# A change to a kernel

A Trainium2 kernel in raw Bass. Each change is traced through the code before it is run; then its result is given, and at the end why.

## The inputs

From the reference program:

~~~python
D_MODEL = 1024
BATCH = 1
SEQ = 2048
DEPTH = 2
CHUNK = 64
D_MIX = D_MODEL
N_GROUPS = 4
GROUP_W = D_MIX // N_GROUPS
HEAD_DIM = 64
N_HEADS_G = GROUP_W // HEAD_DIM
FOX_BLOCK = 128
SWA_WINDOW = 128
SWA_CHUNKS = SWA_WINDOW // CHUNK
SWA_KV_HEADS = 2
KV_W = SWA_KV_HEADS * HEAD_DIM
RWKV_LORA = 64
RWKV_PRE = 3 * GROUP_W + 2 * RWKV_LORA
CONV_WIDTH = 3
ROPE_THETA = 10000.0
EPS = 1e-6
RWKV_LN_EPS = 64e-5
IN_COLS = (GROUP_W, GROUP_W, GROUP_W, N_HEADS_G, GROUP_W,
           RWKV_PRE, GROUP_W,
           GROUP_W, KV_W, KV_W, GROUP_W,
           GROUP_W, GROUP_W, GROUP_W, GROUP_W)
D_IN = 3 * GROUP_W + N_HEADS_G + GROUP_W + RWKV_PRE + GROUP_W + GROUP_W + 2 * KV_W + GROUP_W + 4 * GROUP_W
kernel_name = "hybrid_fox_rwkv7_swa_shortconv_trunk"
_drawn_inputs = setup_inputs
def setup_inputs(seed: int = 0) -> dict:
    key = jax.random.key(seed)
    ks = jax.random.split(key, 24)
    f32 = jnp.float32
    L = DEPTH
    def nrm(k, shape, scale):
        return jax.random.normal(k, shape, f32) * scale
    return {
        "x": nrm(ks[0], (BATCH, SEQ, D_MODEL), 1.0),
        "norm_g": 1.0 + nrm(ks[1], (L, D_MODEL), 0.02),
        "w_in": nrm(ks[2], (L, D_MODEL, D_IN), D_MODEL ** -0.5),
        "fox_b_f": 2.0 + nrm(ks[3], (L, N_HEADS_G), 0.5),
        "fox_q_norm": 1.0 + nrm(ks[4], (L, HEAD_DIM), 0.02),
        "fox_k_norm": 1.0 + nrm(ks[5], (L, HEAD_DIM), 0.02),
        "rwkv_mu": jax.random.uniform(ks[6], (L, RWKV_PRE), f32),
        "rwkv_w0": -3.0 + nrm(ks[7], (L, GROUP_W), 0.5),
        "rwkv_w_up": nrm(ks[8], (L, RWKV_LORA, GROUP_W), 0.1 * RWKV_LORA ** -0.5),
        "rwkv_a0": nrm(ks[9], (L, GROUP_W), 0.1),
        "rwkv_a_up": nrm(ks[10], (L, RWKV_LORA, GROUP_W), 0.5 * RWKV_LORA ** -0.5),
        "rwkv_k_k": 0.85 + nrm(ks[11], (L, GROUP_W), 0.05),
        "rwkv_k_a": 1.0 + nrm(ks[12], (L, GROUP_W), 0.05),
        "rwkv_r_k": nrm(ks[13], (L, N_HEADS_G, HEAD_DIM), 0.1),
        "rwkv_ln_g": 1.0 + nrm(ks[14], (L, GROUP_W), 0.02),
        "rwkv_ln_b": nrm(ks[15], (L, GROUP_W), 0.02),
        "swa_sinks": nrm(ks[16], (L, N_HEADS_G), 0.5),
        "swa_q_norm": 1.0 + nrm(ks[17], (L, HEAD_DIM), 0.02),
        "swa_k_norm": 1.0 + nrm(ks[18], (L, HEAD_DIM), 0.02),
        "conv_w": nrm(ks[19], (L, CONV_WIDTH, GROUP_W), CONV_WIDTH ** -0.5),
        "w_out": nrm(ks[20], (L, D_MIX, D_MODEL), D_MIX ** -0.5),
    }
def setup_inputs(seed=0):
    import zlib
    import numpy as np
    out = dict(_drawn_inputs(seed))
    spreads = {}
    factors = {'fox_q_norm': 8.0,
     'fox_k_norm': 8.0,
     'rwkv_w_up': 8.0,
     'rwkv_a0': 3.029,
     'rwkv_k_k': 4.39,
     'rwkv_ln_g': 7.222,
     'rwkv_ln_b': 6.724,
     'swa_sinks': 8.0,
     'swa_q_norm': 8.0,
     'swa_k_norm': 8.0}
    for name, (base, spread) in spreads.items():
        noise = np.random.default_rng([zlib.crc32(name.encode()), seed]).standard_normal(out[name].shape)
        drawn = base * np.exp(spread * noise) if base else spread * noise
        out[name] = __import__('jax').numpy.asarray(drawn.astype(out[name].dtype))
    for name, factor in factors.items():
        out[name] = (out[name] * factor).astype(out[name].dtype)
    return out
~~~

## The kernel

This version passes the check below. Parts that the changes do not touch are left out, as marked.

~~~python
import concourse.bass as bass
from concourse import mybir
from contextlib import ExitStack
import numpy as np
F32 = mybir.dt.float32
F32R = mybir.dt.float32r
BF16 = mybir.dt.bfloat16
ALU = mybir.AluOpType
ACT = mybir.ActivationFunctionType
AX = mybir.AxisListType
L, T, DM = 2, 2048, 1024
GW, HD, NH = 256, 64, 4
DIN = 3972
KC = DM // 128
TB = 512
NB = T // TB
NT = T // 128
PAD = 64
CH = 64
R_FQ, R_FK, R_FV, R_FF, R_FG = 0, 256, 512, 768, 772
R_PRE, R_RG, R_SQ, R_SK, R_SV, R_SG = 1028, 1924, 2180, 2436, 2564, 2692
# ... lines 22 to 29 left out
class Phase:
# ... lines 31 to 41 left out
    def sem(self, n):
        self.sems.append(self.nc.alloc_semaphore(f"{self.name}_{n}"))
# ... lines 44 to 47 left out
class Projector:
    def __init__(self, P, nc, l, w_in, h_hi, h_lo, projT):
# ... lines 50 to 55 left out
        self.raw_in, self.raw_free, self.whi_rdy = P.sem("raw_in"), P.sem("raw_free"), P.sem("whi_rdy")
# ... lines 57 to 64 left out
    def act_load(self, act, r, m=128):
        act.wait_ge(self.raw_free, 1)
        act.sem_inc(self.raw_free, -1)
        act.dma_start(self.raw[:, :, 0:m], self.wl[:, bass.ds(r, m)].rearrange("(k p) c -> p k c", p=128)).then_inc(self.raw_in, 16)
    def act_split(self, act, q, m=128):
        act.wait_ge(self.raw_in, 16)
        act.sem_inc(self.raw_in, -16)
# ... lines 72 to 112 left out
def phase_project(nc, l, x, w_in, par, consts, projT, h_hi, h_lo):
    with ExitStack() as ctx:
# ... lines 115 to 117 left out
        NX, NG, BT = 4, 3, TB // 128
# ... lines 119 to 132 left out
        def tiles(eng, body):
# ... lines 134 to 139 left out
        def _(sp):
# ... lines 141 to 163 left out
            tiles(sp, body)
# ... lines 165 to 169 left out
        def _(act):
# ... lines 171 to 199 left out
            tiles(act, body)
        @block.gpsimd
        def _(pool):
# ... lines 203 to 210 left out
            tiles(pool, lambda row, q, follows: J.pool_weights(pool, q))
        @block.tensor
        def _(pe):
# ... lines 214 to 236 left out
            tiles(pe, body)
        @block.vector
        def _(v):
# ... lines 240 to 262 left out
            tiles(v, body)
PREP_FILL = (("th", 16), ("lora", 24), ("ssk", 20), ("bs", 36))
SCAN_FILL = (("tok", 7), ("p2", 5), ("s3", 5), ("s4", 4), ("s5", 5), ("s6", 5), ("s7", 6), ("s8", 5), ("s9", 6), ("wz", 6), ("g", 8), ("c0", 10), ("c1", 22), ("y", 2))
assert sum(n for _, n in PREP_FILL) == sum(n for _, n in SCAN_FILL) == 3 * KC * NB
def units_done(plan, stage):
    unit, before = 3 * KC, 0
# ... lines 269 to 272 left out
def phase_rwkv_prep(nc, l, projT, par, lora, consts, rw, pend, w_in, h_hi, h_lo):
    with ExitStack() as ctx:
# ... lines 275 to 289 left out
        names = ("c_in", "half_rdy", "xs_rdy", "v_rdy", "v_st", "th_rdy", "lora_rdy", "t_rdy", "cum_rdy", "exp_rdy", "sqk_rdy", "ssk_rdy", "mx_rdy", "nrm_rdy", "rk_rdy", "bs_rdy", "out_rdy", "out_st", "pend_st")
# ... lines 291 to 303 left out
        def _(sp):
# ... lines 305 to 314 left out
            def body(i, q, row, follows):
                if follows is not None:
                    load(i + 1, 1 - q)
                sp.wait_ge(s["v_rdy"], 1)
                sp.sem_inc(s["v_rdy"], -1)
# ... lines 320 to 337 left out
        def _(v):
# ... lines 339 to 347 left out
            def body(i, q, row, follows):
# ... lines 349 to 359 left out
                ins.then_inc(s["v_rdy"], 1)
# ... lines 361 to 402 left out
        def _(act):
# ... lines 404 to 409 left out
            def body(i, q, row, follows):
# ... lines 411 to 437 left out
                evac("bs")
# ... lines 439 to 446 left out
        def _(pe):
            M = nc.tensor.matmul
            pe.wait_ge(s["c_in"], 64)
            def body(i, q, row, follows):
                tile = J.pe_tile(pe, q)
                def fill(stage):
                    for _ in range(dict(PREP_FILL)[stage]):
# ... lines 454 to 474 left out
                fill("bs")
            units(pe, body)
def phase_rwkv_scan(nc, l, rw, pend, consts, masks, mixT, w_in, projT, h_hi, h_lo):
    with ExitStack() as ctx:
# ... lines 479 to 511 left out
        def tiles(eng, body):
# ... lines 513 to 515 left out
        def _(sp):
# ... lines 517 to 530 left out
            def store(t, row, e):
                for b in range(NB):
                    if b == NB - 1:
                        take(sp, s["y_a"])
                        sp.dma_start(mixT[GW:2 * GW, bass.ds(t * 128, 128)].rearrange("(k p) t -> p k t", p=128), yst[:]).then_inc(s["y_st"], 16)
                    J.sp_store(sp, row, b)
            load(0, 0)
            for t in range(NT):
                if t + 1 < NT:
                    load(t + 1, (t + 1) % 2)
                store(t, R_RG + 128 * t, t % 2)
# ... lines 542 to 545 left out
        def _(pool):
            tiles(pool, lambda t, row, e: J.pool_weights(pool, e))
        @block.tensor
        def _(pe):
# ... lines 550 to 563 left out
            def body(t, row, e):
                tile = J.pe_tile(pe, e)
                def fill(stage):
                    for _ in range(dict(SCAN_FILL)[stage]):
# ... lines 568 to 616 left out
                for c, rdy, done, f in ((0, "s2_d", "s_m", "c0"), (1, "s_d", "s2_m", "c1")):
# ... lines 618 to 627 left out
                    ins.then_inc(s[done], 1)
# ... lines 629 to 634 left out
            tiles(pe, body)
        @block.vector
        def _(v):
# ... lines 638 to 700 left out
            tiles(v, body)
# ... lines 702 to 767 left out
def phase_head_norm(nc, l, projT, par, consts, rope, fa):
    with ExitStack() as ctx:
        P = Phase(nc, ctx, f"hn{l}")
        tiles = [(r * 128, False) for r in range(4)] + [(R_SQ + r * 128, True) for r in range(3)]
        NX, NR = len(tiles), 2 * len(tiles)
        steps = [(4, False), (0, False), (4, True), (5, False), (1, False), (5, True), (6, False), (2, False), (6, True), (3, False)]
        stores = [j for j, turn in steps if turn or not tiles[j][1]]
        pars, gsc = P.sb("pars", [128, NPAR]), P.sb("gsc", [128, NX])
        gather, spread = P.sb("gather", [128, NX, NR]), P.sb("spread", [NR, NX, 128])
# ... lines 777 to 780 left out
        rs, sw = P.sb("rs", [NR, T]), P.sb("sw", [128, T])
        f, g, one, F4 = P.sb("f", [4, T]), P.sb("g", [4, T]), P.sb("one", [4, T]), P.sb("F4", [4, 4, T])
        bk = [P.ps(f"bk{q}", [128, T]) for q in range(2)]
        names = ("c_in", "rope_in", "f_in", "z_rdy", "e_rdy", "cum_rdy", "fhi_rdy", "F_rdy", "F_st", "ss_rdy", "v_rdy", "r_rdy", "bk_rdy", "bk_free", "o_rdy", "st")
# ... lines 785 to 789 left out
        def _(sp):
# ... lines 791 to 793 left out
            sp.dma_start(spread[:], consts[0:NR, C_SPREAD:NCONST].rearrange("p (j c) -> p j c", j=NX)).then_inc(s["c_in"], 16)
            sp.dma_start(perm[:], consts[:, 896:1024]).then_inc(s["c_in"], 16)
            for j, (row, rot) in enumerate(tiles):
# ... lines 797 to 801 left out
            for j in stores:
                sp.wait_ge(s["o_rdy"], 1)
                sp.sem_inc(s["o_rdy"], -1)
                sp.dma_start(projT[tiles[j][0]:tiles[j][0] + 128, PAD:PAD + T], x[j][:]).then_inc(s["st"], 16)
# ... lines 806 to 808 left out
        def _(act):
# ... lines 810 to 825 left out
            act.wait_ge(s["v_rdy"], 1)
            act.sem_inc(s["v_rdy"], -1)
# ... lines 828 to 831 left out
        def _(pe):
# ... lines 833 to 836 left out
            for j in range(NX):
                pe.wait_ge(sq_rdy[j % 2], 1)
                pe.sem_inc(sq_rdy[j % 2], -1)
                for c in range(0, T, TB):
                    ins = M(bk[0][0:NR, c:c + TB], gather[:, j, :], sq[j % 2][:, c:c + TB], start=(j == 0), stop=(j == NX - 1))
# ... lines 842 to 844 left out
            pe.sem_inc(s["r_rdy"], -1)
            for n, (j, turn) in enumerate(steps):
                pe.wait_ge(s["bk_free"], 1)
                pe.sem_inc(s["bk_free"], -1)
                for c in range(0, T, TB):
                    if turn:
                        ins = M(bk[n % 2][:, c:c + TB], perm[:], x[j][:, c:c + TB], start=True, stop=True)
                    else:
                        ins = M(bk[n % 2][:, c:c + TB], spread[:, j, :], rs[:, c:c + TB], start=True, stop=True)
                ins.then_inc(s["bk_rdy"], 1)
        @block.vector
        def _(v):
            V = nc.vector
            v.wait_ge(s["f_in"], 16)
            v.sem_inc(s["f_in"], -16)
            v.wait_ge(s["c_in"], 64)
            V.tensor_scalar(f[:], f[:], pars[0:4, C_BF:C_BF + 1], None, ALU.add)
            v.drain()
            V.scalar_tensor_tensor(g[:], f[:], -1.0, f[:], ALU.mult, ALU.max).then_inc(s["z_rdy"], 1)
            V.tensor_copy(gsc[:], pars[:, C_GN:C_GN + 7])
            v.drain()
            for c in (0, 4):
                V.tensor_scalar(gsc[:, c:c + 2], gsc[:, c:c + 2], HD ** -0.5, None, ALU.mult)
            V.memset(one[:], 1.0)
            V.memset(F4[:, 2:4, :], 1.0)
            v.wait_ge(s["e_rdy"], 1)
            v.sem_inc(s["e_rdy"], -1)
            V.scalar_tensor_tensor(f[:], f[:], 0.0, g[:], ALU.min, ALU.subtract)
            v.drain()
            V.tensor_tensor_scan(g[:], one[:], f[:], 0.0, ALU.mult, ALU.add).then_inc(s["cum_rdy"], 1)
            v.wait_ge(s["fhi_rdy"], 1)
            v.sem_inc(s["fhi_rdy"], -1)
            V.scalar_tensor_tensor(F4[:, 1, :], g[:], -1.0, F4[:, 0, :], ALU.mult, ALU.subtract).then_inc(s["F_rdy"], 1)
            v.wait_ge(s["ss_rdy"], 1)
            v.sem_inc(s["ss_rdy"], -1)
            V.tensor_scalar(rs[:], bk[0][0:NR, :], 1.0 / HD, EPS, ALU.mult, ALU.add).then_inc(s["v_rdy"], 1)
            v.drain().then_inc(s["bk_free"], 2)
            for n, (j, turn) in enumerate(steps):
                v.wait_ge(s["bk_rdy"], 1)
                v.sem_inc(s["bk_rdy"], -1)
                if turn:
                    if j == 4:
                        v.wait_ge(s["rope_in"], 16)
                        v.sem_inc(s["rope_in"], -16)
                    v.drain()
                    V.tensor_tensor(sw[:], bk[n % 2][:], cs[:, 1, :], ALU.mult).then_inc(s["bk_free"], 1)
                    V.tensor_tensor(x[j][:], x[j][:], cs[:, 0, :], ALU.mult)
                    v.drain()
                    V.tensor_tensor(x[j][:], x[j][:], sw[:], ALU.add).then_inc(s["o_rdy"], 1)
                else:
                    V.scalar_tensor_tensor(x[j][:], x[j][:], gsc[:, j:j + 1], bk[n % 2][:], ALU.mult, ALU.mult).then_inc(s["bk_free"], 1)
                    if not tiles[j][1]:
                        v.drain().then_inc(s["o_rdy"], 1)
def phase_fox(nc, l, projT, fa, consts, mixT):
    with ExitStack() as ctx:
        P = Phase(nc, ctx, f"fx{l}")
        two = range(2)
        NQ, QT = T // TB, TB // 128
        NR = 2 * NQ
        KX = HD + 3
        ident, cm = P.sb("ident", [128, 128]), P.sb("cm", [128, 128])
        identb, cmb = P.sb("identb", [128, 128], BF16), P.sb("cmb", [128, 128], BF16)
        ones = P.sb("ones", [128, HD])
        rq, rk = ([P.sb(f"{n}{h}", [HD, 2, TB]) for h in two] for n in ("rq", "rk"))
        rv = P.sb("rv", [128, 2, TB])
        Q1, K1 = ([[P.sb(f"{n}{p}{h}", [128, T], F32R) for h in two] for p in two] for n in ("qa", "ka"))
        Q2, K2 = ([[P.sb(f"{n}{p}{h}", [KX, T], F32R) for h in two] for p in two] for n in ("qb", "kb"))
        vs = [P.sb(f"vs{p}", [128, NT, 128]) for p in two]
        NP = 4
        prob = [P.sb(f"prob{q}", [128, 2, TB]) for q in range(NP)]
        sumd, sump = ([P.sb(f"{n}{e}", [128, 2, TB]) for e in two] for n in ("sumd", "sump"))
        nm = [P.sb(f"nm{p}", [128, 2, NT, NQ]) for p in two]
        LS = P.sb("LS", [128, QT, KX])
        rl = P.sb("rl", [128, TB])
        yo = P.sb("yo", [128, 2, TB])
        SS = [P.ps(f"SS{q}", [128, 2, TB]) for q in two]
        ST = [P.ps(f"ST{h}", [128, TB]) for h in two]
        O, LT = P.ps("O", [128, TB]), P.ps("LT", [128, TB])
        names = ("c_in", "c_rdy", "a_split", "k_split", "d_split", "p_split", "s_rdy", "m_rdy", "x_rdy",
                 "lt_rdy", "lt_free", "l_rdy", "v_rdy", "t_rdy", "p_rdy", "pv_done", "add_d", "add_p", "rl_rdy", "o_free", "rl_free", "yo_rdy")
# ... lines 925 to 955 stand in the diff
                    order.append(turns.pop(0)[1])
            ahead(len(stat[0]))
# ... lines 958 to 964 stand in the diff
                    if R > 0 and j == 0:
# ... lines 966 to 975 stand in the diff
        lt_n = {}
# ... lines 977 to 987 stand in the diff
        def _(sp):
# ... lines 989 to 995 stand in the diff
                p, b = R // NQ, R % NQ
                cols, tok = slice(b * TB, (b + 1) * TB), slice(PAD + b * TB, PAD + (b + 1) * TB)
                if R > 1:
                    sp.wait_ge(s["k_split"], R - 1)
                    sp.wait_ge(s["d_split"], R - 1)
                    sp.wait_ge(s["p_split"], R - 1)
                for h in two:
                    r = (2 * p + h) * HD
                    sp.dma_start(rq[h][:, R % 2], projT[R_FQ + r:R_FQ + r + HD, tok]).then_inc(raw_in[R % 2], 16)
                    sp.dma_start(rk[h][:, R % 2], projT[R_FK + r:R_FK + r + HD, tok]).then_inc(raw_in[R % 2], 16)
                    sp.dma_start(K2[p][h][HD:KX, cols].bitcast(F32), fa[4 * (2 * p + h):4 * (2 * p + h) + 3, cols]).then_inc(raw_in[R % 2], 16)
                if R > 1:
                    sp.wait_ge(s["lt_rdy"], lt_n["v", R - 2])
                sp.dma_start(rv[:, R % 2], projT[R_FV + 2 * p * HD:R_FV + 2 * p * HD + 128, tok]).then_inc(v_in[R % 2], 16)
                if R > 3:
                    store(R - 4)
            for R in range(NR - 4, NR):
                store(R)
            for q in two:
                sp.wait_ge(yo_st[q], 16 * NQ)
        @block.gpsimd
        def _(pool):
            G = nc.gpsimd
            G.memset(ones[:], 1.0)
            G.memset(LS[:], 1.0)
            pool.drain()
            for p in two:
                for h in two:
                    G.tensor_copy(Q2[p][h][HD:KX, :], LS[HD:KX, 0, 0:1].to_broadcast([KX - HD, T]))
# ... lines 1025 to 1031 stand in the diff
                    for h in two:
                        ins = G.tensor_copy(Q1[p][h][HD:128, Q * TB:(Q + 1) * TB], rq[h][:, R % 2])
                    ins.then_inc(s["p_split"], 1)
                if k == "m":
                    if by_pool(nt):
                        lo = max(0, x - QT * Q) * 128
                        pool.wait_ge(s["p_rdy"], 2 * (nt + 1))
                        pool.drain()
                        if x == 1:
                            if R > 2:
                                pool.wait_ge(s["lt_rdy"], lt_n["u", R - 2])
                            G.tensor_copy(sump[R % 2][:], prob[nt % NP][:]).then_inc(s["add_p"], 1)
                        else:
                            G.tensor_tensor(sump[R % 2][:, :, lo:TB], sump[R % 2][:, :, lo:TB], prob[nt % NP][:, :, lo:TB], ALU.add).then_inc(s["add_p"], 1)
                    nt += 1
        @block.tensor
        def _(pe):
            M, Tr = nc.tensor.matmul, nc.tensor.transpose
            pe.wait_ge(s["c_in"], 32)
            pe.wait_ge(s["c_rdy"], 2)
# ... lines 1052 to 1058 stand in the diff
                    pe.wait_ge(s["o_free"], R)
                for h in two:
# ... lines 1061 to 1067 stand in the diff
                        pe.wait_ge(s["lt_free"], lt_n[k, R] - 1)
                    for j in range(QT):
                        ins = Tr(LT[:, j * 128:(j + 1) * 128], rv[:, R % 2, j * 128:(j + 1) * 128], ident[:])
                    ins.then_inc(s["lt_rdy"], 1)
                if k == "s":
# ... lines 1073 to 1080 stand in the diff
                        ins = M(SS[ns % 2][:, h, 0:w], Q2[p][h][0:HD + 2, t * 128:(t + 1) * 128], K2[p][h][0:HD + 2, c * TB:c * TB + w], start=True, stop=(c < Q))
                        if c == Q:
                            ins = M(SS[ns % 2][:, h, w - 128:w], identb[:], cmb[:], start=False, stop=True)
                    ins.then_inc(s["s_rdy"], 1)
                    ns += 1
                if k == "l":
                    pe.wait_ge(s["x_rdy"], R + 1)
                    pe.wait_ge(s["lt_free"], lt_n[k, R] - 1)
                    for j in range(QT):
                        ins = Tr(LT[0:KX, j * 128:(j + 1) * 128], LS[:, j, :], ident[:])
                    ins.then_inc(s["lt_rdy"], 1)
                if k == "m":
# ... lines 1093 to 1103 stand in the diff
                        o, a, b = ST[h][:, lo:TB], slice(x * 128, (x + 1) * 128), slice(Q * TB + lo, (Q + 1) * TB)
                        M(o, K1[p][h][:, a], Q1[p][h][:, b], start=True, stop=False)
                        ins = M(o, K2[p][h][:, a], Q2[p][h][:, b], start=False, stop=not diag)
                        if diag:
                            ins = M(ST[h][:, lo:lo + 128], cmb[:], identb[:], start=False, stop=True)
                        ins.then_inc(s["t_rdy"], 1)
                    if late is not None:
                        values(*late)
                    late = (R, x, nt)
                    nt += 1
                if k == "o" and R == NR - 1:
                    values(*late)
                if k == "u":
                    n = last[R] - 1
                    pe.wait_ge(s["add_d"], adds_d[n])
                    if Q > 0:
                        pe.wait_ge(s["add_p"], adds_p[n])
                    pe.wait_ge(s["lt_free"], lt_n[k, R] - 1)
                    for h in two:
                        ins = M(LT[64 * h:64 * h + 64, :], ones[:], sumd[R % 2][:, h, :], start=True, stop=(Q == 0))
                    if Q > 0:
                        for h in two:
                            ins = M(LT[64 * h:64 * h + 64, :], ones[:], sump[R % 2][:, h, :], start=False, stop=True)
                    ins.then_inc(s["lt_rdy"], 1)
        @block.vector
        def _(v):
            V = nc.vector
            v.wait_ge(s["c_in"], 32)
            V.tensor_copy(identb[:], ident[:])
            V.tensor_copy(cmb[:], cm[:])
            v.drain().then_inc(s["c_rdy"], 1)
            ns = nt = 0
            late = None
# ... lines 1137 to 1143 stand in the diff
                    if R > 1:
                        v.wait_ge(s["lt_rdy"], lt_n["u", R - 2])
                    V.tensor_copy(sumd[R % 2][:], prob[i % NP][:]).then_inc(s["add_d"], 1)
                else:
# ... lines 1148 to 1154 stand in the diff
                    V.tensor_tensor(Q1[p][h][0:HD, c], rq[h][:, R % 2], Q2[p][h][0:HD, c].bitcast(F32), ALU.subtract)
                    ins = V.tensor_tensor(K1[p][h][HD:128, c], rk[h][:, R % 2], K2[p][h][0:HD, c].bitcast(F32), ALU.subtract)
                    if h == 1:
                        ins.then_inc(s["d_split"], 1)
                if k == "v":
                    v.wait_ge(s["lt_rdy"], lt_n[k, R])
                    V.tensor_copy(vs[p][:, QT * Q:QT * Q + QT, :], LT[:].rearrange("p (j c) -> p j c", j=QT)).then_inc(s["lt_free"], 1)
                    v.drain().then_inc(s["v_rdy"], 1)
                if k == "s":
                    t, c = stat[Q][x]
                    v.wait_ge(s["s_rdy"], ns + 1)
                    V.tensor_reduce(nm[p][:, :, t, c:c + 1], SS[ns % 2][:, :, 0:width(t, c)], AX.X, ALU.max, negate=True).then_inc(s["m_rdy"], 1)
                    ns += 1
                if k == "x":
                    if R > 0:
                        v.wait_ge(s["lt_rdy"], lt_n["l", R - 1])
                    v.drain()
                    for h in two:
                        a = (HD + 2, HD // 2 + 2)[h]
                        ins = V.tensor_reduce(LS[:, :, a:a + 1].rearrange("p t o -> p (t o)"), nm[p][:, h, QT * Q:QT * Q + QT, 0:Q + 1], AX.X, ALU.min)
                    ins.then_inc(s["x_rdy"], 1)
                if k == "m":
                    if late is not None:
                        add(*late)
                    late = (R, x, nt)
                    nt += 1
                if k == "o":
                    if R == NR - 1:
                        add(*late)
                if k == "u":
                    v.wait_ge(s["rl_rdy"], R + 1)
                    v.wait_ge(s["o_free"], R + 1)
                    V.tensor_tensor(yo[:, R % 2], yo[:, R % 2], rl[:], ALU.mult).then_inc(s["rl_free"], 1)
                    v.drain().then_inc(s["yo_rdy"], 1)
        @block.scalar
        def _(act):
            A = nc.scalar.activation
            nc.scalar.preload_act_table_set("natural_log_exp_and_others")
            nt = 0
            late = None
            def inverse(R):
                act.wait_ge(s["lt_rdy"], lt_n["u", R])
                if R > 0:
                    act.wait_ge(s["rl_free"], R)
                A(rl[:], LT[:], ACT.Ln).then_inc(s["lt_free"], 1)
# ... lines 1200 to 1206 stand in the diff
                    if R == 0:
                        act.wait_ge(s["c_rdy"], 2)
                    A(Q2[p][x][0:HD, c], rq[x][:, R % 2], ACT.Copy)
                    ins = A(K2[p][x][0:HD, c], rk[x][:, R % 2], ACT.Copy)
                    if x == 1:
                        act.drain().then_inc(s["a_split"], 1)
                if k == "r" and x == 2:
                    for h in two:
                        ins = A(K1[p][h][0:HD, c], rk[h][:, R % 2], ACT.Copy)
                    ins.then_inc(s["k_split"], 1)
                if k == "l":
                    act.wait_ge(s["lt_rdy"], lt_n[k, R])
                    for h in two:
                        a = (HD, HD // 2)[h]
                        ins = A(Q2[p][h][HD:KX, c], LT[a:a + 3, :], ACT.Copy)
                    ins.then_inc(s["lt_free"], 1)
                    act.drain().then_inc(s["l_rdy"], 1)
                if k == "o":
                    act.wait_ge(s["pv_done"], last[R])
                    if R > 1:
                        act.wait_ge(yo_st[R % 2], 16 * (R // 2))
                    A(yo[:, R % 2], O[:], ACT.Copy).then_inc(s["o_free"], 1)
                if k == "m":
                    lo = max(0, x - QT * Q) * 128
                    if nt >= NP:
                        act.wait_ge(s["pv_done"], nt - NP + 1)
                        act.wait_ge(s["add_d"], adds_d[nt - NP])
                        if adds_p[nt - NP]:
                            act.wait_ge(s["add_p"], adds_p[nt - NP])
                    for h in two:
                        act.wait_ge(s["t_rdy"], 2 * nt + 1 + h)
                        A(prob[nt % NP][:, h, lo:TB], ST[h][:, lo:TB], ACT.Exp).then_inc(s["p_rdy"], 1)
                    nt += 1
                if k == "u":
                    inverse(R)
def phase_swa_out(nc, l, projT, rw, par, consts, mixT, w_out, source, target):
    with ExitStack() as ctx:
        P = Phase(nc, ctx, f"so{l}")
        two = range(2)
        half = [slice(0, 64), slice(64, 128)]
        GC = 4
        B = GC * CH
        N = T // B
        KO = (0, 1, 2, 3, 6, 7, 4, 5)
        PAIRS = KO[0::2]
        wo_hi, wo_lo = P.sb("wo_hi", [128, KC, DM], F32R), P.sb("wo_lo", [128, KC, DM], F32R)
        NW = 5
        raw = [P.sb(f"raw{i}", [128, DM]) for i in range(NW)]
        ident, pars = P.sb("ident", [128, 128]), P.sb("pars", [128, NPAR])
        identb, none = P.sb("identb", [128, 128], BF16), P.sb("none", [128, CH], BF16)
        sink = P.sb("sink", [128, 2, 1])
        q = [P.sb(f"q{e}", [128, 2, B]) for e in two]
        k, v = ([P.sb(f"{n}{e}", [128, PAD + B]) for e in two] for n in ("k", "v"))
        va, pt = P.sb("va", [128, GC, 128]), P.sb("pt", [128, 2, GC, 128])
        pr = [P.sb(f"pr{e}", [128, 2, GC, 128]) for e in two]
        mx, es, ls = ([P.sb(f"{n}{e}", [128, 2, GC]) for e in two] for n in ("mx", "es", "ls"))
        y, g = ([P.sb(f"{n}{e}", [128, KC, B]) for e in two] for n in ("y", "g"))
        cv = [P.sb(f"cv{e}", [128, 3, 2, B + 2]) for e in two]
        bv = [P.sb(f"bv{e}", [128, 2, B]) for e in two]
        th = P.sb("th", [128, KC, B])
        m_hi, m_lo = ([P.sb(f"{n}{e}", [128, KC, B], F32R) for e in two] for n in ("m_hi", "m_lo"))
        NS = 4
        stage = [P.sb(f"stage{d}", [128, TB]) for d in range(NS)]
        S, PT = P.ps("S", [128, 2, GC, 128]), P.ps("PT", [128, 2, GC, 128])
        O, VT = P.ps("O", [128, GC, 2, CH]), P.ps("VT", [128, GC, 128])
        acc = [P.ps(f"acc{e}", [128, TB]) for e in two]
        names = ("c_in", "c_rdy", "s_rdy", "s_free", "x_rdy", "e_rdy", "l_rdy", "p_rdy", "t_rdy", "t_ev", "v_tr", "v_ev", "o_rdy", "o_ev",
                 "th_rdy", "g_rdy", "bv_rdy", "mix_rdy", "hi_rdy", "lo_rdy", "whi_rdy", "wlo_d", "wlo_p", "acc_rdy", "acc_free", "out_rdy")
        s = {n: P.sem(n) for n in names}
        a_in, g_in, y_in, cv_in = ([P.sem(f"{n}{e}") for e in two] for n in ("a_in", "g_in", "y_in", "cv_in"))
        w_in = [P.sem(f"w_in{c}") for c in range(KC)]
        x_in, x_st = ([P.sem(f"{n}{d}") for d in range(NS)] for n in ("x_in", "x_st"))
        block = ctx.enter_context(nc.Block())
        periods = range(-1, N)
        def by_pool(i):
            return i % 2 == 1
        @block.sync
        def _(sp):
            def load_attention(n):
                e = n % 2
# ... lines 1287 to 1289 left out
                sp.dma_start(k[e][:], projT[R_SK:R_SK + 128, n * B:n * B + PAD + B]).then_inc(a_in[e], 16)
                for h in two:
                    sp.dma_start(q[e][half[h]], projT[R_SQ + 128 * h:R_SQ + 128 * h + 128, PAD + n * B:PAD + (n + 1) * B].rearrange("(q c) t -> c q t", c=64)).then_inc(a_in[e], 16)
                sp.dma_start(v[e][:], projT[R_SV:R_SV + 128, n * B:n * B + PAD + B]).then_inc(a_in[e], 16)
            def load_rest(n):
                e, tok = n % 2, slice(n * B, (n + 1) * B)
                if n > 1:
                    sp.wait_ge(s["lo_rdy"], 4 * (n - 1))
                for i, r in enumerate((R_CB, R_CC, R_CX)):
                    sp.dma_start(cv[e][:, i], projT[r:r + GW, n * B + PAD - 2:(n + 1) * B + PAD].rearrange("(k p) t -> p k t", p=128)).then_inc(cv_in[e], 16)
                for i, r in ((0, R_FG), (2, R_RG), (6, R_CG)):
                    sp.dma_start(g[e][:, i:i + 2, :], projT[r:r + GW, PAD + n * B:PAD + (n + 1) * B].rearrange("(k p) t -> p k t", p=128)).then_inc(g_in[e], 16)
                for h in two:
                    sp.dma_start(g[e][half[h], 4:6, :], projT[R_SG + 128 * h:R_SG + 128 * h + 128, PAD + n * B:PAD + (n + 1) * B].rearrange("(q c) t -> c q t", c=64)).then_inc(g_in[e], 16)
                sp.dma_start(y[e][:, 0:4, :], mixT[0:512, tok].rearrange("(k p) t -> p k t", p=128)).then_inc(y_in[e], 16)
                sp.dma_start(bv[e][:], rw[5 * GW:6 * GW, tok].rearrange("(k p) t -> p k t", p=128)).then_inc(y_in[e], 16)
            def part(x, n, d):
                return x[n * B + d // 2 * 128:n * B + (d // 2 + 1) * 128, d % 2 * TB:(d % 2 + 1) * TB]
# ... lines 1308 to 1311 left out
            def store(n, d):
                sp.wait_ge(s["out_rdy"], NS * n + d + 1)
                sp.dma_start(part(target, n, d), stage[d][:]).then_inc(x_st[d], 16)
# ... lines 1315 to 1324 left out
            for n in range(N):
                if n + 2 < N:
                    load_rest(n + 2)
                for d in range(NS):
                    store(n, d)
# ... lines 1330 to 1439 left out
        def _(pe):
# ... lines 1441 to 1457 left out
            def turns(n):
# ... lines 1459 to 1495 left out
            for n in periods:
                if n >= 0:
                    product(n, 0)
                if n + 1 < N:
                    turns(n + 1)
# ... lines 1501 to 1511 left out
        def _(ve):
# ... lines 1513 to 1543 left out
            def convolve(n):
# ... lines 1545 to 1550 left out
                for p in two:
                    V.tensor_scalar(y_[:, 6 + p, :], cv_[:, 1, p, 2:B + 2], pars[:, C_CW + 4 + p:C_CW + 5 + p], None, ALU.mult)
                for w in (1, 0):
                    ve.drain()
                    for p in two:
                        V.scalar_tensor_tensor(y_[:, 6 + p, :], cv_[:, 1, p, w:B + w], pars[:, C_CW + 2 * w + p:C_CW + 2 * w + p + 1], y_[:, 6 + p, :], ALU.mult, ALU.add)
                ve.drain()
                V.tensor_tensor(y_[:, 6:8, :], y_[:, 6:8, :], cv_[:, 0, :, 2:B + 2], ALU.mult)
# ... lines 1559 to 1612 left out
def hybrid_trunk(nc, x, w_in, w_out, par, lora, consts, masks, rope, out, layers=L, debug=None):
    def dram(n, shape):
        return nc.dram_tensor(n, shape, F32, kind="ExternalOutput" if debug else "Internal").ap()
# ... lines 1616 to 1670 left out
def kernel(**inputs):
# ... lines 1672 to 1681 left out
    args = [nc.dram_tensor(n, v.shape, F32, kind="ExternalInput").ap() for n, v in feeds.items()]
    args.append(nc.dram_tensor("out", (T, DM), F32, kind="ExternalOutput").ap())
# ... lines 1684 to 1686 left out
~~~

## The check

Each version is built for the chip and then run in the instruction-level simulator with its race detector on. The run must end, and the outputs must be finite and agree with the reference within bounds. A version can fail by a data race, a semaphore race, a deadlock, NaN or inf, wrong values, a read of memory that it has not written, or a refusal by the build. The simulator fills memory that was never written with NaN and refuses most reads of bytes that still belong to an earlier tile. The race detector takes semaphore waits and drains, with what follows from them, as order. Queue order serves between TensorE's matmuls and transposes, except in the row-tile case below; on another engine it does not order a compute instruction's write after an earlier compute instruction's read, whatever the distance. It also counts as data races, when nothing orders them, two engines on one PSUM bank and 32-partition quadrant, reads included; two matmuls from different row tiles of one tiling mode into one bank and quadrant; and two Pool instructions in which different Q7 cores both read or both write the same 16 partitions, the cores being counted from each operand's start partition. A wait on an engine's compute instruction covers its earlier compute instructions. Most reads of SBUF or PSUM bytes last written under another tensor's name are refused, padding included.

## Change 1, to the kernel above

~~~diff
--- before.py
+++ after.py
@@ -925,31 +925,41 @@
         s = {n: P.sem(n) for n in names}
         raw_in, v_in, yo_st = ([P.sem(f"{n}{b}") for b in two] for n in ("raw_in", "v_in", "yo_st"))
         block = ctx.enter_context(nc.Block())
+        rounds = [(0, Q) for Q in range(NQ)] + [(1, NQ - 1 - Q) for Q in range(NQ)]
+        blocks = [min(R + 1, NQ) if R < NQ else 2 * NQ for R in range(NR)]
         stat = [[(t, c) for t in range(QT * Q, QT * Q + QT) for c in range(Q + 1)] for Q in range(NQ)]
         keys = [QT * Q + QT for Q in range(NQ)]
         def width(t, c):
             return min(TB, (t + 1) * 128 - c * TB)
         def plan():
             beside = [("r", 0, i) for i in range(4)] + [("v", 0, 0)]
+            splits = [(R, [("r", B, i) for B in bs for i in range(4)]) for R, bs in ((0, (1,)), (1, (2,)), (2, (3, 4)), (3, (5, 6, 7)))]
+            splits = dict(splits)
             for R in range(NR):
-                n = len(stat[R % NQ])
+                n, todo = len(stat[rounds[R][1]]), splits.get(R, [])
                 for i in range(n):
-                    if R + 1 < NR and i >= n - 4:
-                        beside.append(("r", R + 1, i - n + 4))
+                    if todo and i >= n - len(splits[R]):
+                        beside.append(todo.pop(0))
+                        if beside[-1][2] == 3 and beside[-1][1] > R + 1:
+                            beside.append(("v", beside[-1][1], 0))
                     beside.append(("s", R, i))
                 beside.append(("x", R, 0))
-                if R + 1 < NR:
+                if R + 1 < NQ:
                     beside.append(("v", R + 1, 0))
             turns, order, done, ns, nm = [], [], 0, 0, 0
-            total = sum(len(stat[R % NQ]) for R in range(NR))
+            total = sum(len(stat[Q]) for p, Q in rounds)
+            start = [sum(keys[Q] for p, Q in rounds[:R]) for R in range(NR)]
+            due = [sum(len(stat[Q]) for p, Q in rounds[:R + 1]) for R in range(NR)]
             def ahead(goal):
                 nonlocal done, ns
                 while done < len(beside) and (ns < goal or beside[done][0] == "x"):
+                    if beside[done][0] == "x" and turns:
+                        order.append(turns.pop(0)[1])
                     order.append(beside[done])
                     ns += beside[done][0] == "s"
                     if beside[done][0] == "x":
                         r = beside[done][1]
-                        turns.append((min(nm + 4, max(nm, sum(keys[i % NQ] for i in range(r)) - 1)), ("l", r, 0)))
+                        turns.append((min(nm + 4, max(nm, start[r] - 1)), ("l", r, 0)))
                     done += 1
             def turned(now):
                 while turns and turns[0][0] <= now:
@@ -958,7 +968,7 @@
             turned(1)
             ahead(len(stat[0]) + 3)
             for R in range(NR):
-                for j in range(keys[R % NQ]):
+                for j in range(keys[rounds[R][1]]):
                     turned(nm)
                     order.append(("m", R, j))
                     nm += 1
@@ -966,10 +976,11 @@
                         order.append(("o", R - 1, 0))
                     if R > 0 and j == 2:
                         order.append(("u", R - 1, 0))
-                    goal = len(stat[0]) + 3 + min(nm, 24) * 3 // 2 + max(0, nm - 24) * 19 // 20
+                    goal = 0
                     for r in range(1, NR):
-                        if nm >= sum(keys[i % NQ] for i in range(r)) - 4:
-                            goal = max(goal, sum(len(stat[i % NQ]) for i in range(r + 1)))
+                        if nm + 4 >= start[r - 1]:
+                            goal = due[r - 1] + (due[r] - due[r - 1]) * min(1, (nm + 4 - start[r - 1]) / (start[r] - start[r - 1]))
+                    goal = int(goal)
                     ahead(min(total, goal))
             return order + [("o", NR - 1, 0), ("u", NR - 1, 0)]
         order = plan()
@@ -977,11 +988,11 @@
         for k, R, x in order:
             if k in "lvu":
                 lt_n[k, R] = len(lt_n) + 1
-        tiles = [(R, j) for R in range(NR) for j in range(keys[R % NQ])]
-        last = [sum(keys[r % NQ] for r in range(R + 1)) for R in range(NR)]
+        tiles = [(R, j) for R in range(NR) for j in range(keys[rounds[R][1]])]
+        last = [sum(keys[Q] for p, Q in rounds[:R + 1]) for R in range(NR)]
         def by_pool(n):
             R, j = tiles[n]
-            return R % NQ > 0 and j % 2 == 1
+            return rounds[R][1] > 0 and j % 2 == 1
         adds_p = [sum(by_pool(i) for i in range(n + 1)) for n in range(len(tiles))]
         adds_d = [n + 1 - adds_p[n] for n in range(len(tiles))]
         @block.sync
@@ -989,7 +1000,7 @@
             sp.dma_start(ident[:], consts[:, 0:128]).then_inc(s["c_in"], 16)
             sp.dma_start(cm[:], consts[:, 1024:1152]).then_inc(s["c_in"], 16)
             def store(R):
-                p, Q = R // NQ, R % NQ
+                p, Q = rounds[R]
                 sp.wait_ge(s["yo_rdy"], R + 1)
                 sp.dma_start(mixT[2 * p * HD:2 * p * HD + 128, Q * TB:(Q + 1) * TB], yo[:, R % 2]).then_inc(yo_st[R % 2], 16)
             for R in range(NR):
@@ -1025,7 +1036,7 @@
             pool.drain().then_inc(s["c_rdy"], 1)
             nt = 0
             for k, R, x in order:
-                p, Q = R // NQ, R % NQ
+                p, Q = divmod(R, NQ) if k in "rv" else rounds[R]
                 if k == "r" and x == 0:
                     pool.wait_ge(raw_in[R % 2], 96 * (R // 2 + 1))
                     pool.drain()
@@ -1052,7 +1063,7 @@
             ns = nt = 0
             late = None
             def values(R, j, i):
-                p, Q = R // NQ, R % NQ
+                p, Q = rounds[R]
                 lo = max(0, j - QT * Q) * 128
                 pe.wait_ge(s["p_rdy"], 2 * (i + 1))
                 if j == 0 and R > 0:
@@ -1061,7 +1072,7 @@
                     ins = M(O[64 * h:64 * h + 64, lo:TB], vs[p][:, j, 64 * h:64 * h + 64], prob[i % NP][:, h, lo:TB], start=(j == 0), stop=(j == keys[Q] - 1))
                 ins.then_inc(s["pv_done"], 1)
             for k, R, x in order:
-                p, Q = R // NQ, R % NQ
+                p, Q = divmod(R, NQ) if k in "rv" else rounds[R]
                 if k == "v":
                     pe.wait_ge(v_in[R % 2], 16 * (R // 2 + 1))
                     if lt_n[k, R] > 1:
@@ -1073,8 +1084,10 @@
                     t, c = stat[Q][x]
                     w = width(t, c)
                     if x == 0:
-                        pe.wait_ge(s["a_split"], R + 1)
-                        pe.wait_ge(raw_in[R % 2], 96 * (R // 2 + 1))
+                        pe.wait_ge(s["a_split"], blocks[R])
+                        pe.wait_ge(raw_in[0], 96 * ((blocks[R] + 1) // 2))
+                        if blocks[R] > 1:
+                            pe.wait_ge(raw_in[1], 96 * (blocks[R] // 2))
                     if ns > 1:
                         pe.wait_ge(s["m_rdy"], ns - 1)
                     for h in two:
@@ -1093,11 +1106,11 @@
                     lo = max(0, x - QT * Q) * 128
                     diag = x >= QT * Q
                     if x == 0:
-                        pe.wait_ge(s["k_split"], R + 1)
-                        pe.wait_ge(s["d_split"], R + 1)
-                        pe.wait_ge(s["p_split"], R + 1)
+                        pe.wait_ge(s["k_split"], blocks[R])
+                        pe.wait_ge(s["d_split"], blocks[R])
+                        pe.wait_ge(s["p_split"], blocks[R])
                         pe.wait_ge(s["l_rdy"], R + 1)
-                        pe.wait_ge(s["v_rdy"], R + 1)
+                        pe.wait_ge(s["v_rdy"], blocks[R])
                     for h in two:
                         if nt > 0:
                             pe.wait_ge(s["p_rdy"], 2 * nt - 1 + h)
@@ -1137,7 +1150,7 @@
             def add(R, j, i):
                 if by_pool(i):
                     return
-                Q = R % NQ
+                Q = rounds[R][1]
                 lo = max(0, j - QT * Q) * 128
                 v.wait_ge(s["p_rdy"], 2 * (i + 1))
                 if j == 0:
@@ -1148,7 +1161,7 @@
                     v.drain()
                     V.tensor_tensor(sumd[R % 2][:, :, lo:TB], sumd[R % 2][:, :, lo:TB], prob[i % NP][:, :, lo:TB], ALU.add).then_inc(s["add_d"], 1)
             for k, R, x in order:
-                p, Q = R // NQ, R % NQ
+                p, Q = divmod(R, NQ) if k in "rv" else rounds[R]
                 if k == "r" and x > 1:
                     c, h = slice(Q * TB, (Q + 1) * TB), x - 2
                     v.wait_ge(s["a_split"], R + 1)
@@ -1200,7 +1213,7 @@
                 act.drain()
                 A(rl[:], rl[:], ACT.Exp, scale=-1.0).then_inc(s["rl_rdy"], 1)
             for k, R, x in order:
-                p, Q = R // NQ, R % NQ
+                p, Q = divmod(R, NQ) if k in "rv" else rounds[R]
                 c = slice(Q * TB, (Q + 1) * TB)
                 if k == "r" and x < 2:
                     act.wait_ge(raw_in[R % 2], 96 * (R // 2 + 1))
~~~

### Trace

1. Hunks in order.
 - Plan: new `rounds` (pair 1 taken backwards) and `blocks`. `plan()` gets `splits`, which brings the "r" steps of blocks 1 to 7 into the stats of rounds 0 to 3, plus a new `goal`; `start` and `due` replace sums.
 - Loop `keys[rounds[R][1]]`; `tiles`, `last`, `by_pool` follow `rounds`.
 - `store(R)`: destination from `rounds[R]`.
 - Pool, PE, Vector and Scalar loops: `divmod(R, NQ)` for "r" and "v", otherwise `rounds[R]`.
 - PE: waits on `a_split`, `raw_in`, `k_split`, `d_split`, `p_split`, `v_rdy` use `blocks[R]`.
 - The SP load loop is not altered, and no buffer or bank is added.

2. Tables. NQ = 4, QT = 4, NR = 8. `keys` = 4, 8, 12, 16. `rounds` = (0,0), (0,1), (0,2), (0,3), (1,3), (1,2), (1,1), (1,0). `blocks` = 1, 2, 3, 4, 8, 8, 8, 8. `stat` lengths by Q are 4, 8, 12, 16. `start` = 0, 4, 12, 24, 40, 56, 68, 76. `due` = 4, 12, 24, 40, 56, 68, 76, 80. Indices agree: round 4 attends 16 key tiles of pair 1, so it needs all of blocks 4 to 7, hence 8.

3. Does `todo` shrinking spoil `i >= n - len(splits[R])`? `todo` is the same list as `splits[R]`. Round 3: n = 16, 12 items. i = 4: 4 >= 4, pop. i = 5: 5 >= 16 - 11, pop. i = 15: 15 >= 15, pop. All twelve are placed: block 5 at i = 4..7, block 6 at 8..11, block 7 at 12..15. Rounds 0, 1 and 2 place 4, 4 and 8 likewise. "v" follows the last step of blocks 4, 5, 6 and 7; blocks 1 to 3 get theirs from `if R + 1 < NQ`. Each "v" appears once.

4. PE waits on the first trips. Round 0: `a_split` 1, `raw_in[0]` 96, `raw_in[1]` skipped. Round 1: `a_split` 2, `raw_in[0]` 96, `raw_in[1]` 96. Round 3: 192 and 192. Round 4: 384 and 384, which is blocks 0, 2, 4, 6 and 1, 3, 5, 7 at six DMAs each. Counts fit. A later load's increments cannot stand in for an earlier block's, because load R waits for the splits of block R - 2, and those waited for the full earlier count.

5. Split buffers. `rq[h][:, R % 2]` is refilled for block R only after `k_split`, `d_split` and `p_split` reach R - 1, and "r" steps stay in block order. `rv` waits for `lt_n["v", R - 2]`, in block order too. Pair 1's `K2`, `Q2`, `K1` and `Q1` are separate tiles from pair 0's, so splitting early overwrites nothing in use.

6. Do the loads arrive early enough for the early splits? The SP loop, unaltered, reads: loads of block R, then
 `if R > 3: store(R - 4)`.
 `store(R)` begins `sp.wait_ge(s["yo_rdy"], R + 1)`. SP's instruction stream is a single sequence: the Trainium skill's DMA Bandwidth and Descriptors page says that a semaphore wait for a DMA happens on the issuing sequencer before dispatch. So load 5 follows `yo_rdy` >= 1, load 6 follows `yo_rdy` >= 2, and load 7 follows `yo_rdy` >= 3. `yo_rdy` rises only in Vector's "u" step, one per round. Load 7 therefore requires ("u", 2).

7. Where does the order put these? `("u", R - 1)` is appended after m j = 2 of round R: u0 at nm = 7, u1 at nm = 15, u2 at nm = 27. In the stats of round 3, r = 3 is the last r meeting `nm + 4 >= start[r - 1]` for nm from 8 to 19, and goal = 24 + 16 * (nm - 8) / 12.
 - Block 5's first "r" precedes the stat with ns = 28, so goal must reach 29: nm = 12 (24 + 5.33 = 29). u0 came at nm = 7, so that closes.
 - Block 6's first "r" precedes ns = 32, so goal must reach 33: nm = 14 gives 32, nm = 15 gives 33. The u1 append stands above the `ahead` call in the same trip, so u1 comes first. That closes narrowly.
 - Block 7's first "r" precedes ns = 36, so goal must reach 37: nm = 17 gives 36, nm = 18 gives 37. So ("r", 7, 0) is appended after m number 18, inside round 2, with u2 only at nm = 27.

8. Could an engine run u2 without passing r7? Scalar walks `order` in sequence: at ("r", 7, 0) it meets `act.wait_ge(raw_in[R % 2], 96 * (R // 2 + 1))`, that is `raw_in[1]` >= 384. Blocks 1, 3 and 5 supply 288. The last 96 come from load 7. Pool has the same wait at its x == 0. Scalar's later steps, the exps of round 2 from tile 18 on, ("o", 2) and `inverse(2)`, all stand behind that wait. Vector's u2 needs `rl_rdy` >= 3, which `inverse(2)` gives. So `yo_rdy` stays at 2.

9. Closing the loop: SP after load 6 executes `store(2)`, waiting for `yo_rdy` >= 3; load 7 stands behind it. Scalar waits for load 7 before it can produce round 2's result. Neither depends on timing. Could the stores after the loop help? `for R in range(NR - 4, NR)` comes later still. Could `lt_rdy` or the split waits let SP skip ahead? They only add conditions. The order without this change put block 7's splits into round 6's stats, a load needing round 2 at most, so the ring is new.

10. Anything met earlier? Up to tile 18, load 5 needs splits of block 3 and v3, both placed in the stats of rounds 2 and earlier; load 6 needs splits of block 4 and v4, both placed in round 2's stats. `sumd`, `sump` and `yo` keep parity by round with unchanged waits. `LS` keeps its wait on the previous "l". `turns` is popped before a second x, so "l" steps stay in round order. No race or unwritten read shows before the stop.

11. Weighing: the ring SP `store(2)` → Vector u2 → Scalar r7 → SP load 7 is certain on every schedule, in the first layer's attention phase. The forecast is a hang in which `yo_rdy` stands at 2 and `raw_in[1]` at 288.

Verdict before the run: it deadlocks (chance of passing: 3 in 100).

### Result

The version deadlocked.

~~~text
DeadlockException: Deadlock detected!
simulate(): machine quiescent with 27 timeline(s) still parked — deadlock:
  core 0 I-12527: parked on SemWait { wait: SyncWait { sync_type: semaphore, id: 121, ant_name: Some("fx0_yo_rdy"), wait_mode: sem_ge_imm, wait_value: Some(3), wait_reg: None }, receive_overhead_ns: 0 }
  core 0 I-12611: parked on SemWait { wait: SyncWait { sync_type: semaphore, id: 123, ant_name: Some("fx0_raw_in1"), wait_mode: sem_ge_imm, wait_value: Some(384), wait_reg: None }, receive_overhead_ns: 8 }
  core 0 I-13132: parked on SemWait { wait: SyncWait { sync_type: semaphore, id: 114, ant_name: Some("fx0_p_rdy"), wait_mode: sem_ge_imm, wait_value: Some(37), wait_reg: None }, receive_overhead_ns: 29 }
  core 0 I-14204: parked on SemWait { wait: SyncWait { sync_type: semaphore, id: 114, ant_name: Some("fx0_p_rdy"), wait_mode: sem_ge_imm, wait_value: Some(38), wait_reg: None }, receive_overhead_ns: 11 }
[cut]
~~~

## Trying a fix

Step 9's ring: I-12527 is `store(2)` awaiting `fx0_yo_rdy` 3; I-12611, awaiting `fx0_raw_in1` 384, fits its block 7 splits. The message is cut. The repair can free load 7 from round results; moving the stores behind the loads keeps the new order.

~~~diff
--- before.py
+++ after.py
@@ -1019,7 +1019,5 @@
                     sp.wait_ge(s["lt_rdy"], lt_n["v", R - 2])
                 sp.dma_start(rv[:, R % 2], projT[R_FV + 2 * p * HD:R_FV + 2 * p * HD + 128, tok]).then_inc(v_in[R % 2], 16)
-                if R > 3:
-                    store(R - 4)
-            for R in range(NR - 4, NR):
+            for R in range(NR):
                 store(R)
             for q in two:
~~~

Load 7 then needs only the splits and values of block 5, ordered by about tile 15, before its own splits at 18. `store(0)` follows load 7 and still precedes ("o", 2), whose `yo_st` wait needs it. Counts stay the same. One risk is that v4 precedes v3, so `v_rdy` 4 does not cover v3; the `lt_free` wait before ("l", 3) does. Unprinted lines leave some doubt. Chance of passing: 85 in 100.

The patched version passed the check.

The pass confirms that the cycle is gone and that no second fault stops the check; the patched version was not run on a chip. The patch cures the fault. It gives up stores 0 to 2 going out between loads: each now follows load 7, as store 3 did before. `plan()` still puts v4 before v3, which has no part in the hang. The pass fits the forecast's `lt_free` argument but does not test it alone.

## Why change 1 failed

A queue that issues both loads and stores must not hold a load behind the store of a result whose computation has to wait, in an engine's program order, behind the use of that load. The rule is the code's own wait order; the debugging page of the Trainium skill lists an unsatisfiable set of semaphore waits as a cause of hangs. Before the change, the results that each load waited for came ahead of its splits in `order`. A chip would hang too (not run).

The trace in hindsight. The forecast was right. Steps 7 and 8 decided it: ("r", 7, 0) at nm = 18 against u2 at nm = 27, with Scalar held at its wait for load 7. The supplied 288 and the nm counts come from the code. The result also settles step 7's narrow point: the stop came at the store's wait for 3, so `store(1)` was passed and block 6 did not block first. Step 5's block order for the "v" steps does not hold for blocks 3 and 4: v4 precedes v3. Step 10 places v3 in the stats of round 2 or earlier; it stands after x2, between the stats of rounds 2 and 3, which is still early enough for load 5. The patched version passed all the same.

To carry over. When a change moves work that consumes a load earlier in a planned order, check what the load's issuing queue waits for before it, such as a store of a result that now comes later than the consumer.
